# A change to a kernel

A Trainium2 kernel in Tile. Each change is traced through the code before it is run; then its result is given, and at the end why.

## The inputs

From the reference program:

~~~python
D_MODEL = 1024
BATCH = 1
SEQ = 256
DEPTH = 2
EPS = 1e-6
GLA_HEADS = 4
GLA_DK = 128
GLA_DV = 256
GLA_GATE_RANK = 16
GLA_GATE_TAU = 16.0
GLA_CHUNK = 64
GLA_PROJ = GLA_HEADS * (2 * GLA_DK + 2 * GLA_DV) + GLA_GATE_RANK
SWA_HEADS = 16
SWA_KV_HEADS = 4
SWA_GROUP = SWA_HEADS // SWA_KV_HEADS
SWA_HEAD_DIM = 64
SWA_WINDOW = 128
SWA_BLOCK = 128
ROT_DIM = SWA_HEAD_DIM // 4
ROPE_THETA = 500000.0
PEER_HEADS = 8
PEER_N_KEYS = 128
PEER_EXPERTS = PEER_N_KEYS * PEER_N_KEYS
PEER_TOPK = 16
PEER_QDIM = 256
PEER_BLOCK = 128
CHUNK = 64
Q_BLOCK = 128
D_FF = 4 * D_MODEL
A_HEADS = 4
A_DQK = 128
A_DV = D_MODEL // A_HEADS
B_HEADS = 8
B_NOPE = 128
B_ROPE = 64
B_VDIM = D_MODEL // B_HEADS
B_QLORA = 384
B_KVLORA = 256
ROPE_THETA_2 = 10000.0
N_A = DEPTH // 2
N_B = DEPTH - N_A
A_PROJ = A_HEADS * (2 * A_DQK + A_DV) + D_MODEL + 2 * A_HEADS
_drawn_inputs = setup_inputs
def setup_inputs(seed=0):
    out = dict(first_inputs(seed))
    for name, value in second_inputs(seed + 1).items():
        if name != "x":
            out[name + "_2"] = value
    return out
def setup_inputs(seed=0):
    import zlib
    import numpy as np
    out = dict(_drawn_inputs(seed))
    spreads = {}
    factors = {'norm_g': 3.314,
     'gla_b_g2': 4.359,
     'gla_norm_g': 7.062,
     'kv_mod_b': 6.407,
     'kv_norm_g': 8.0,
     'swa_sinks': 8.0,
     'mod_b_2': 2.682,
     'norm_g_2': 3.094,
     'a_head_norm_2': 8.0,
     'b_q_norm_2': 8.0,
     'kv_mod_b_2': 8.0,
     'kv_norm_2': 8.0,
     'kv_lora_norm_2': 8.0}
    for name, (base, spread) in spreads.items():
        noise = np.random.default_rng([zlib.crc32(name.encode()), seed]).standard_normal(out[name].shape)
        drawn = base * np.exp(spread * noise) if base else spread * noise
        out[name] = __import__('jax').numpy.asarray(drawn.astype(out[name].dtype))
    for name, factor in factors.items():
        out[name] = (out[name] * factor).astype(out[name].dtype)
    return out
~~~

## The kernel

This version passes the check below. Parts that the changes do not touch are left out, as marked.

~~~python
from collections import deque
from contextlib import ExitStack
import numpy as np
import concourse.bass as bass
import concourse.tile as tile
from concourse import act_sets, mybir
from concourse._compat import with_exitstack
F32 = mybir.dt.float32
F32R = mybir.dt.float32r
I32 = mybir.dt.int32
U32 = mybir.dt.uint32
AF = mybir.ActivationFunctionType
ALU = mybir.AluOpType
X = mybir.AxisListType.X
PSUM = bass.MemoryType.PSUM
TABLES = {n: i for i, n in enumerate(act_sets.set_names())}
T = 256
D = 1024
KD = D // 128
# ... lines 20 to 42 left out
def _constants():
# ... lines 44 to 48 left out
    def rot(head, half):
# ... lines 50 to 55 left out
    out["rot1"] = rot(64, 8)
    out["rot2"] = rot(64, 32)
    out["cmask"] = (p[:, None] <= f[None, :]) & (p[:, None] // 64 == f[None, :] // 64)
    swa = np.full((128, 384), NEG)
# ... lines 60 to 71 left out
    out["sel"] = sel.reshape(128, 512)
# ... lines 73 to 85 left out
def _om(w):
    k, n = w.shape
    w = w.reshape(k // 128, 128, n // 128, 128)
    return [w[:, :, j].transpose(1, 0, 2).reshape(128, k) for j in range(n // 128)]
def _kom(w):
    k, n = w.shape
    b = w.reshape(k // 128, 128, n // 128, 128).transpose(1, 0, 2, 3).reshape(128, -1)
    return [b[:, i:i + 1024] for i in range(0, b.shape[1], 1024)]
def _km(w):
    return [w[k:k + 128] for k in range(0, w.shape[0], 128)]
def _pad(w, n):
    return np.concatenate([w, np.zeros((w.shape[0], n - w.shape[1]), w.dtype)], 1)
def _weight_chunks(a):
    c = []
    def zipped(*lists):
        return [x for group in zip(*lists) for x in group]
    w = a["gla_w_in"][0]
    c += zipped(_km(w[:, 2048:3072]), _km(w[:, 1024:2048]))
    c += _om(_pad(w[:, 3072:3088], 128))
# ... lines 105 to 111 stand in the diff
        r += [v[:, j] for j in range(128)]
# ... lines 113 to 121 stand in the diff
        heads += [lo, lo + 4]
    wq = a["swa_w_q"][0].reshape(D, 16, 64)[:, heads].reshape(D, D)
    wo = a["swa_w_out"][0].reshape(16, 64, D)[heads].reshape(D, D)
    c += _kom(wq[:, :256]) + _om(wq[:, 256:])
    c += _km(wo)
# ... lines 127 to 138 stand in the diff
    c += _km(w[:, 1024:2048])
    c += _om(np.repeat(w[:, 3072:3080], 32, axis=1))
    c += zipped(_om(w[:, 512:1024]), _om(w[:, :512]))
    og = w[:, 2048:3072].reshape(4, 2, 128, 2, 512).transpose(3, 0, 2, 1, 4)
    c += [og[e, i].reshape(128, 1024) for e in range(2) for i in range(4)]
    c += _km(a["a_w_out_2"][0])
    c += ffn(0)
    wd = a["w_dkv_2"]
    c += _kom(np.concatenate([wd, wd[:, 256:320]], 1))
    c += _kom(a["b_w_qa_2"][0])
    wu = a["w_ukv_2"].reshape(256, 8, 256)
    kn = _om(wu[:, :, :128].reshape(256, 1024))
    c += [np.concatenate(kn[4 * i:4 * i + 4], 1) for i in range(2)]
    c += _km(wu[:, :, 128:].reshape(256, 1024))
    wb = a["b_w_qb_2"][0].reshape(384, 8, 192)
    for j in range(4):
        rope = np.concatenate([wb[:, 2 * j, 128:], wb[:, 2 * j + 1, 128:]], 1)
        c.append(np.concatenate(_om(rope) + _om(wb[:, 2 * j, :128]), 1))
        c += _om(wb[:, 2 * j + 1, :128])
# ... lines 158 to 173 left out
def _mods(base, parts):
    for q in parts:
        MOD_ORDER.extend(range(base + 8 * q, base + 8 * q + 8))
# ... lines 177 to 184 left out
def _mod_tiles(a):
    def rows(w):
        return w.T.reshape(-1, 128, D)
# ... lines 188 to 196 left out
def _columns(a):
    def col(v):
        return np.asarray(v).reshape(-1, 128).T
# ... lines 200 to 214 left out
class Stream:
    RAW, HI, LO = 3, 3, 3
    def __init__(self, k, dram):
        self.k, self.nc, self.dram = k, k.nc, dram
        self.off = [0]
        for w in WIDTHS:
            self.off.append(self.off[-1] + 128 * w)
# ... lines 222 to 226 left out
            t = self.k.wpool.tile([128, 1024], F32, name="wraw", bufs=self.RAW)
# ... lines 228 to 231 left out
    def high(self, upto):
        while self.nh < min(upto, len(WIDTHS)):
            i, w = self.nh, WIDTHS[self.nh]
            t = self.k.wpool.tile([128, 1024], F32R, name="whi", bufs=self.HI)
            self.nc.scalar.copy(t[:, :w], self.raw[i][:, :w])
            self.hi[i] = t
            self.nh += 1
    def low(self, upto):
        while self.nl < min(upto, len(WIDTHS)):
            i, w = self.nl, WIDTHS[self.nl]
            t = self.k.wpool.tile([128, 1024], F32R, name="wlo", bufs=self.LO)
            self.nc.vector.tensor_sub(t[:, :w], self.raw.pop(i)[:, :w], self.hi[i][:, :w].bitcast(F32))
            self.lo[i] = t
            self.nl += 1
    def prepare(self, ahead=0):
        i = self.at + ahead
        self.high(i + self.HI)
        self.low(i + self.LO)
        self.load(i + self.LO + self.RAW)
    def next(self, budget=1400, prepare=True):
        i = self.at
        if prepare:
            self.prepare()
            self.k.pump(budget)
        self.at += 1
        return self.hi.pop(i), self.lo.pop(i)
class Region:
    def __init__(self, ap):
        self.ap, self.at, self.tags = ap, 0, {}
    def tile(self, shape, dtype, name=None, tag=None, bufs=1):
        n = int(np.prod(shape[1:]))
        key = tag or name
        if key not in self.tags:
            self.tags[key] = ([self.cut(n) for _ in range(bufs)], [0])
# ... lines 266 to 271 stand in the diff
        self.at += n
        return t
class Stats:
    def __init__(self, k, pool, dim, n, name=None):
        self.k, self.pool, self.dim, self.n, self.name = k, pool, dim, n, name
        self.seen, self.squares, self.ready, self.first = 0, deque(), deque(), True
        self.ss = k.pw([128, T])
    def add(self, src):
        q = self.pool.tile([128, T], F32, name="sq", tag="sq", bufs=6)
        self.k.nc.scalar.activation(q, src, AF.Square)
        self.squares.append((self.seen, q))
        self.seen += 1
    def pairs(self, lag=0):
        while self.squares and self.squares[0][0] + lag < self.seen:
# ... lines 286 to 294 left out
            self.ready.append((i, q))
    def sums(self):
        while self.ready:
            i, q = self.ready.popleft()
            self.k.nc.tensor.matmul(self.ss, self.k.ones, q, start=self.first, stop=i == self.n - 1,
                                    skip_group_check=True)
            self.first = False
    def close(self):
# ... lines 303 to 306 left out
        r = k.keep.tile([128, T], F32, name="r", tag="r") if self.name is None else \
            self.pool.tile([128, T], F32, name=self.name, tag=self.name)
        nc.scalar.activation(r, self.ss, AF.Ln, scale=1.0 / self.dim, bias=k.eps)
        nc.scalar.activation(r, r, AF.Exp, scale=-0.5)
        return r
class Kernel:
    def __init__(self, ctx, tc, ins, out, dump=None, stop=None):
# ... lines 314 to 317 left out
        self.live = []
# ... lines 319 to 339 left out
        for _ in self.mod_gen or ():
# ... lines 341 to 350 left out
    def col(self, name, i=0, n=1):
        o = COLS[name][0] + i
        return self.cols[:, o:o + n]
# ... lines 354 to 358 left out
    def pw(self, shape):
        return self.psum.tile(shape, F32, name="w", tag="w", bufs=4)
    def pacc(self):
        return [self.psum.tile([128, 512], F32, name="acc", tag="acc", bufs=4) for _ in range(4)]
# ... lines 363 to 371 left out
    def linear(self, out, x, chunk, n=KD, at=0):
        wh, wl = chunk
# ... lines 374 to 376 left out
    def linears(self, outs, x, each=lambda: None):
        n = len(outs)
        for c in range(n):
            wh, wl = self.w.next()
            for i in range(8):
                k, j = divmod(8 * c + i, n)
                s = slice(i * 128, (i + 1) * 128)
                self.mm3(outs[j], (wh[:, s], wl[:, s]), (x[0][:, k], x[1][:, k]), k == 0, k == KD - 1)
            each()
    def accumulate(self, acc, chunk, x, first, last, each=lambda d: None):
        wh, wl = chunk
# ... lines 388 to 393 left out
    def tokens(self, acc, x, chunk, k, first, last):
        wh, wl = chunk
# ... lines 396 to 402 left out
    def mods(self, lo, hi, pool, bufs, ahead=2, each=False, c=None):
        tiles = {}
# ... lines 405 to 414 left out
        if c is not None and not each:
            self.act_c()
        for i in range(lo, hi):
# ... lines 418 to 420 left out
            self.nc.vector.scalar_tensor_tensor(t, t, 1.0, self.cact, op0=ALU.mult, op1=ALU.mult,
                                                accum_out=self.modc[:, n:n + 1])
            if each:
                self.nc.vector.tensor_add(self.modc[:, n:n + 1], self.modc[:, n:n + 1], self.col("modb", n))
            elif n % 8 == 7:
                self.nc.vector.tensor_add(self.modc[:, n - 7:n + 1], self.modc[:, n - 7:n + 1],
                                          self.col("modb", n - 7, 8))
# ... lines 428 to 441 left out
    def rstd(self, pool, srcs, dim, name, between):
        st = Stats(self, pool, dim, len(srcs), name)
        for s in srcs:
            st.add(s)
        between()
        return st.close()
    def x_stats(self, pool, update=lambda d: None):
        st = Stats(self, pool, D, KD)
        for d in range(KD):
            update(d)
            st.add(self.x[:, d])
            if d % 2:
                st.pairs(2)
        self.r = st.close()
    def gain(self, pool, sc, g, name):
        a = pool.tile([128, 8], F32, name=name, tag=name)
        self.nc.vector.scalar_tensor_tensor(a, self.modc[:, sc:sc + 8], 1.0, g, op0=ALU.add,
                                            op1=ALU.mult)
        return a
    def pair(self, pool, n, name, bufs=1):
        return (pool.tile([128, n, T], F32R, name=name + "h", tag=name + "h", bufs=bufs),
# ... lines 463 to 475 stand in the diff
        t = pool.tile([128, T], F32, name="nt", tag="nt", bufs=3)
        nc.vector.scalar_tensor_tensor(t, s, a, r, op0=ALU.mult, op1=ALU.mult)
        if b is None:
            nc.scalar.copy(h[0][:, d], t)
        else:
            nc.scalar.activation(h[0][:, d], t, AF.Identity, bias=b)
        if between is not None:
            between()
        def low():
            hi = h[0][:, d].bitcast(F32)
            if b is None:
                nc.vector.tensor_sub(h[1][:, d], t, hi)
            else:
                nc.vector.scalar_tensor_tensor(h[1][:, d], t, b, hi, op0=ALU.add, op1=ALU.subtract)
        return low
    def xs(self):
        return [self.x[:, d] for d in range(KD)]
    def split(self, pool, src, shape, name, bufs=2):
        h = pool.tile(shape, F32R, name=name + "h", tag=name + "h", bufs=bufs)
        l = pool.tile(shape, F32R, name=name + "l", tag=name + "l", bufs=bufs)
        self.nc.scalar.copy(h, src)
        self.nc.vector.tensor_sub(l, src, h.bitcast(F32))
        return h, l
    def evacuate(self, acc, dst):
        for i, (a, d) in enumerate(zip(acc, dst)):
            (self.nc.vector.tensor_copy if i % 2 else self.nc.scalar.copy)(d, a)
    def add_gated(self, pool, acc, x, g, first=False):
        chunk = self.w.next(prepare=False)
        st = Stats(self, pool, D, KD)
        def each(d):
            self.nc.vector.scalar_tensor_tensor(self.x[:, d], self.part(acc, d), self.modc[:, g + d:g + d + 1],
                                                self.x[:, d], op0=ALU.mult, op1=ALU.add)
            st.add(self.x[:, d])
            if d % 2:
                st.pairs(2)
        self.accumulate(acc, chunk, x, first, True, each)
        self.r = st.close()
    def add_sandwich(self, pool, acc, x, g, gn, last=False):
        nc = self.nc
        gg = pool.tile([128, 8], F32, name="gg", tag="gg")
        nc.vector.tensor_mul(gg, self.modc[:, g:g + 8], gn)
        chunk = self.w.next(prepare=False)
        st = Stats(self, pool, D, KD, "ry")
        def each(d):
            st.add(self.part(acc, d))
            if d % 2:
                st.pairs(2)
        self.accumulate(acc, chunk, x, False, True, each)
        ry = st.close()
        def update(d):
            t = pool.tile([128, T], F32, name="nt", tag="nt", bufs=3)
            nc.vector.scalar_tensor_tensor(t, self.part(acc, d), gg[:, d:d + 1], ry, op0=ALU.mult, op1=ALU.mult)
# ... lines 528 to 543 left out
        nc.vector.tensor_scalar(a, a, self.col(inv), None, op0=ALU.mult)
# ... lines 545 to 560 left out
        nc.scalar.activation(c, a, AF.Sin, scale=0.5)
# ... lines 562 to 566 left out
    def rotate(self, pool, ps, rot, cos, sin, outs, scale=1.0):
        nc = self.nc
        xs = pool.tile([128, T], F32, name="rx", tag="rx", bufs=3)
        nc.scalar.copy(xs, ps)
        yield
        p = self.pw([128, T])
        nc.tensor.matmul(p, rot, xs, start=True, stop=True)
        t = pool.tile([128, T], F32, name="rt", tag="rt", bufs=2)
        nc.vector.tensor_mul(t, p, sin)
        nc.vector.tensor_mul(xs, xs, cos)
        for part, dst in outs:
            nc.vector.tensor_add(dst[part], xs[part], t[part])
        yield
    def run(self):
        nc, tc, ctx = self.nc, self.tc, self.ctx
        self.wpool = ctx.enter_context(tc.tile_pool(name="wpool", bufs=1))
        self.keep = ctx.enter_context(tc.tile_pool(name="keep", bufs=1))
        self.psum = ctx.enter_context(tc.tile_pool(name="psum", bufs=1, space=PSUM))
# ... lines 585 to 591 left out
        self.modc = self.keep.tile([128, 224], F32, name="modc")
# ... lines 593 to 609 left out
    def step(self):
        for g in list(self.live):
            try:
                next(g)
            except StopIteration:
                self.live.remove(g)
    def head_norm(self, P, o, scale, ss):
        junk = P.tile([128, 256], F32, name="junk", tag="junk", bufs=2)
        self.nc.scalar.activation(junk, o, AF.Square, scale=scale, accum_out=ss)
    def head_rstd(self, rr, ss):
        nc = self.nc
        nc.scalar.activation(rr, ss, AF.Ln, scale=1.0 / 256, bias=self.eps)
        nc.scalar.activation(rr, rr, AF.Exp, scale=-0.5)
# ... lines 623 to 654 left out
    def gla(self):
        with self.tc.tile_pool(name="gla", bufs=1, reuse_waits="tile") as P:
            self._gla(P)
    def _gla(self, P):
# ... lines 659 to 663 left out
        for _ in range(3):
# ... lines 665 to 668 left out
        og, acc = [self.pw([128, 512]) for _ in range(4)], self.pacc()
        ga = P.tile([128, 8], F32, name="ga")
        for k in range(KD):
# ... lines 672 to 679 left out
            low = self.normed_tile(P, self.x[:, k], self.r, ga[:, k:k + 1], self.modc[:, k:k + 1], h, k,
# ... lines 681 to 757 left out
        def head(hd):
# ... lines 759 to 793 left out
            self.head_out(o[:, hd], hd, oT, self.col("gla_g", 0, 2))
            yield
        acc = self.pacc()
        starts = {1: [gates(0)], 2: [gates(1)], 6: [head(0)], 7: [head(1)], 8: [head(2)], 9: [head(3)]}
        for n in range(19):
            if n == 7:
                self.mod_rate = 1.75
            if n < 9:
                p = self.pw([128, T])
                self.linear(p, h, w.next())
                if n == 0:
                    nc.scalar.copy(gl, p)
                elif n % 2:
                    nc.scalar.copy(ks[:, n // 2], p)
                else:
                    nc.scalar.activation(qs[:, n // 2 - 1], p, AF.Copy, scale=128.0 ** -0.5)
            elif n < 12:
                self.pump(0)
            else:
                i = n - 12
                self.accumulate(acc, w.next(), (oT[0][:, i], oT[1][:, i]), i == 0, False)
            self.live += starts.get(n, [])
            self.step()
        self.finish_mods()
        self.add_gated(P, acc, (oT[0][:, 7], oT[1][:, 7]), 16)
    def peer(self, l):
        nc, tc, w = self.nc, self.tc, self.w
        base = 48 * l
        with tc.tile_pool(name=f"peer{l}", bufs=1, reuse_waits="tile") as Q:
            AG = Q.tile([128, 128, T], F32, name="AG")
            with tc.tile_pool(name=f"peeru{l}", bufs=1, reuse_waits="tile") as P:
                self._peer_u(P, AG, l, base)
            if l == 0:
                self.late = self.later.enter_context(tc.tile_pool(name="rope1", bufs=1, side="right"))
            with tc.tile_pool(name=f"peerv{l}", bufs=1, reuse_waits="tile") as P:
# ... lines 829 to 831 left out
                for j in range(127):
                    if j == 16 and l == 0:
                        self.rotary = [self.late.tile([128, T], F32, name=n) for n in ("cos", "sin")]
                        scratch = [AG[:, i] for i in range(3)]
                        scratch[0] = scratch[0].bitcast(I32)
                        self.bg.append(self.rope("inv1", *self.rotary, scratch))
                    if j == 2:
                        self.start_mods(mods, 0.62 if l == 0 else 0.5)
                    while ahead < min(128, j + 2):
                        wp[ahead] = self.split(P, AG[:, ahead], [128, T], "W", 3)
                        ahead += 1
                    self.accumulate(acc, w.next(), wp.pop(j), j == 0, False)
                self.finish_mods()
                self.tables("natural_log_exp_and_others")
# ... lines 846 to 855 stand in the diff
        t4 = lambda n, name, dt=F32: Z.tile([128, n], dt, name)
        bhsk = lambda t: t.rearrange("p (b h s k) -> p b h s k", b=2, h=8, s=2)
        sk = t4(256, "sk").rearrange("p (s n) -> p s n", s=2)
        nc.sync.dma_start(sk, self.ins["subkeys"][l])
        V, I, If = bhsk(t4(512, "V")), bhsk(t4(512, "I", U32)), bhsk(t4(512, "If"))
        C = t4(256, "C").rearrange("p (b h k) -> p b h k", b=2, h=8)
        CI = t4(256, "CI", U32).rearrange("p (b h k) -> p b h k", b=2, h=8)
# ... lines 863 to 867 left out
        sm = t4(32, "sm").rearrange("p (n b h) -> p n b h", n=2, b=2)
        gT = P.tile([128, 2, T], F32, name="gT")
        iT = P.tile([128, 2, T], F32, name="iT")
        iota16 = self.iota[:, None, 0:16].to_broadcast([128, 16, 16])
        wide = [128, 16, 16]
        def best(items):
            n = (len(items) and items[0][2].shape[-1]) + 70
# ... lines 875 to 886 left out
        def topk_head(hd):
            yield from best([(V[:, b, hd, s], I[:, b, hd, s], S[:, b, hd, s])
                             for b in range(2) for s in range(2)])
            for b in range(2):
                nc.vector.tensor_tensor(cand[:, b].rearrange("p (a k) -> p a k", a=16),
                                        V[:, b, hd, 0, :, None].to_broadcast(wide),
                                        V[:, b, hd, 1, None, :].to_broadcast(wide), op=ALU.add)
# ... lines 894 to 901 left out
            for n, (s, b) in enumerate(each):
                nc.vector.tensor_tensor(eq[:, n], PA[:, s, b, :, None].to_broadcast(wide), iota16,
                                        op=ALU.is_equal)
            yield 1350
            for n, (s, b) in enumerate(each):
# ... lines 907 to 912 left out
        def topk_end():
# ... lines 914 to 927 left out
            for b in range(2):
# ... lines 929 to 933 left out
                nc.scalar.copy(gT[:, 0, t], p[:, 0])
                nc.scalar.activation(gT[:, 1, t], p[:, 0], AF.Copy, scale=-1.0)
                nc.scalar.copy(iT[:, 0:2, t], p[:, 1:3])
                yield -1
        banks = [a.rearrange("p (u i) -> p u i", u=4) for a in self.pacc()]
        done = {"tiles": 0, "tokens": 0}
        def place():
            iota4 = self.iota[:, None, :].to_broadcast([128, 4, 128])
            made = {}
            for n in range(T // 4 + 2):
                if n >= 2:
                    m, d = n - 2, done["tiles"]
                    dst = AG[:, :, 4 * m:4 * m + 4].rearrange("p i t -> p t i")
# ... lines 947 to 954 left out
                if n < T // 4:
                    o1 = P.tile([128, 4, 128], F32, name="o1", tag="o1", bufs=2)
                    o2 = P.tile([128, 4, 128], F32, name="o2", tag="o2", bufs=2)
                    s = slice(4 * n, 4 * n + 4)
                    nc.vector.tensor_tensor(o1, iota4, iT[:, 0, s, None].to_broadcast([128, 4, 128]),
                                            op=ALU.is_equal)
                    t = 4 * n + 3
                    nc.vector.tensor_scalar(o2[:, 3], self.iota, iT[:, 1, t:t + 1], gT[:, 0, t:t + 1],
                                            op0=ALU.is_equal, op1=ALU.mult)
                    for u in range(3):
                        t = 4 * n + u
                        nc.scalar.activation(o2[:, u], self.iota, AF.Abs, scale=-1.0,
                                             bias=iT[:, 1, t:t + 1])
                    for u in range(3):
                        t = 4 * n + u
                        nc.scalar.activation(o2[:, u], o2[:, u], AF.Relu, scale=gT[:, 1, t:t + 1],
                                             bias=gT[:, 0, t:t + 1])
                    made[n] = (o1, o2)
                yield 1e9
        def query(i, p):
            q = Z.tile([128, T], F32, "q", bufs=3)
            nc.scalar.copy(q, p)
            yield
            ps = self.pw([128, 2, 128])
            for b in range(2):
                nc.tensor.matmul(ps[:, b], q[:, b * 128:(b + 1) * 128], sk[:, i % 2], start=True, stop=True)
            nc.scalar.copy(S[:, :, i // 2, i % 2], ps)
            if i % 2:
                self.bg.append(topk_head(i // 2))
                if i == 15:
# ... lines 985 to 997 stand in the diff
            self.step()
        def evac(j, p):
            n = done["tokens"]
            if n < T:
                nc.scalar.activation(AG[:, j, n:], p[:, n:], AF.Gelu)
            if n:
                ge = P.tile([128, T], F32, name="ge", tag="ge", bufs=2)
                nc.scalar.activation(ge[:, :n], p[:, :n], AF.Gelu)
                nc.vector.tensor_mul(AG[:, j, :n], AG[:, j, :n], ge[:, :n])
            done["tiles"] = j + 1
        prev = None
        for j in range(128):
            if j == 90:
                self.finish(TK)
            if TK not in self.bg and not self.live and PL is not None:
                if next(PL, None) is None:
                    PL = None
            ch = w.next()
            p = self.pw([128, T])
            self.linear(p, h, ch)
            self.step()
            if prev is not None:
# ... lines 1020 to 1022 left out
        for _ in PL or ():
            pass
    def swa(self):
        with self.tc.tile_pool(name="swa", bufs=1, reuse_waits="tile") as P:
            self._swa(P)
        self.later.close()
    def _swa(self, P):
        nc, w = self.nc, self.w
        rot = self.const("rot1", P)
        mask = self.const("swa", P)
        kz = P.tile([128, 4, T], F32, name="kz")
        nc.gpsimd.memset(kz, 0.0)
        vz = P.tile([128, 4, 2, 128], F32, name="vz")
# ... lines 1036 to 1071 stand in the diff
                ps = self.pw([128, 384])
                nc.tensor.matmul(ps[:, 0:128], q[:, 0:128], kz[:, kv + e, 0:128], start=True, stop=True)
                nc.tensor.matmul(ps[:, 128:384], q[:, 128:256], kz[:, kv + e], start=True, stop=True)
                nc.vector.scalar_tensor_tensor(sm[:, e], ps, 0.125, mask, op0=ALU.mult, op1=ALU.add)
            yield from self.softmax(P, sm, st, [self.col("sinks", hd) for hd in heads])
            pT = yield from self.transposed(P, sm)
            po = self.pw([128, T])
            for e in range(2):
                nc.tensor.matmul(po[:, :128], vz[:, kv + e, 0], pT[e][:, 0], start=e == 0, stop=e == 1)
            for e in range(2):
                nc.tensor.matmul(po[:, 128:], vz[:, kv + e, 0], pT[e][:, 1], start=e == 0, stop=False)
                nc.tensor.matmul(po[:, 128:], vz[:, kv + e, 1], pT[e][:, 2], start=False, stop=e == 1)
# ... lines 1084 to 1090 stand in the diff
        acc = self.pacc()
        for n in range(2, 15):
            if n < 8:
                p = self.pw([128, T])
                self.linear(p, h, w.next())
                self.live.append(attend(n, p))
            else:
                i = n - 8
                self.accumulate(acc, w.next(), (oT[0][:, i], oT[1][:, i]), i == 0, False)
            self.step()
        assert not self.live
        self.add_gated(P, acc, (oT[0][:, 7], oT[1][:, 7]), 48 + 16)
    def softmax(self, P, sm, st, sinks):
        nc = self.nc
        rm = st[:, :, 0:3]
        parts = [(e, b, (slice(0, 128), slice(128, 384))[b]) for e in range(2) for b in range(2)]
        nc.vector.tensor_reduce(rm, sm.rearrange("p e (m k) -> p e m k", m=3), axis=X, op=ALU.max)
        nc.vector.tensor_tensor(rm[:, :, 1:2], rm[:, :, 1:2], rm[:, :, 2:3], op=ALU.max)
        if sinks is not None:
            for e in range(2):
                nc.vector.tensor_scalar(rm[:, e, 0:2], rm[:, e, 0:2], sinks[e], None, op0=ALU.max)
            for e in range(2):
                nc.vector.tensor_scalar(st[:, e, 8:10], rm[:, e, 0:2], sinks[e], -1.0, op0=ALU.subtract,
                                        op1=ALU.mult)
        nc.vector.tensor_scalar(st[:, :, 4:6], rm[:, :, 0:2], -1.0, None, op0=ALU.mult)
        yield
        for e, b, s in parts:
            nc.scalar.activation(sm[:, e, s], sm[:, e, s], AF.Exp, bias=st[:, e, 4 + b:5 + b],
                                 accum_out=st[:, e, 6 + b:7 + b])
        if sinks is not None:
            nc.scalar.activation(st[:, :, 8:10], st[:, :, 8:10], AF.Exp)
            nc.vector.tensor_add(st[:, :, 6:8], st[:, :, 6:8], st[:, :, 8:10])
        nc.vector.reciprocal(st[:, :, 10:12], st[:, :, 6:8])
        yield
        for e, b, s in parts:
            nc.scalar.activation(sm[:, e, s], sm[:, e, s], AF.Copy, scale=st[:, e, 10 + b:11 + b])
        yield
    def transposed(self, P, sm):
        nc, out = self.nc, []
        for e in range(2):
            pt = self.pw([128, 3, 128])
            for m in range(3):
                nc.tensor.transpose(pt[:, m], sm[:, e, m * 128:(m + 1) * 128], self.ident)
            t = P.tile([128, 3, 128], F32, name="pT", tag="pT", bufs=4)
            nc.scalar.copy(t, pt)
            out.append(t)
        yield
        return out
    def final_norm(self):
        nc = self.nc
        with self.tc.tile_pool(name="fin", bufs=1, reuse_waits="tile") as P:
            r = self.r
            self.r = None
            def update(d):
                nc.vector.scalar_tensor_tensor(self.x[:, d], self.x[:, d], self.col("final_g", d), r,
                                               op0=ALU.mult, op1=ALU.mult)
            self.x_stats(P, update)
    def mlstm(self):
        self.late = self.later.enter_context(self.tc.tile_pool(name="rope2", bufs=1, side="right"))
        self.rotary = [self.late.tile([128, T], F32, name=n) for n in ("cos", "sin")]
        scratch = [self.late.tile([128, T], d, name=n) for n, d in (("pi", I32), ("a", F32), ("k", F32))]
        with self.tc.tile_pool(name="mlstm", bufs=1, reuse_waits="tile") as P:
            self._mlstm(P, scratch)
    def _mlstm(self, P, scratch):
# ... lines 1155 to 1161 stand in the diff
        nc.gpsimd.memset(reset, 1.0)
        nc.gpsimd.memset(reset[:, :, 0:1], 0.0)
        low = P.tile([128, 4, 64], F32, name="low")
        nc.gpsimd.memset(low, 0.0)
        nc.gpsimd.memset(low[:, :, 0:1], -3.0e38)
        kd = P.tile([128, H, 2, 2, 128], F32, name="kd")
        nc.gpsimd.memset(kd, 0.0)
        qz = P.tile([128, H, 2, 2, 128], F32, name="qz")
# ... lines 1170 to 1193 left out
        oT = self.pair(P, 8, "oT")
        def gates():
            nc.scalar.activation(A, fp, AF.Abs)
            nc.scalar.activation(A, A, AF.Exp, scale=-1.0)
            nc.scalar.activation(A, A, AF.Ln, bias=self.one)
            yield
            nc.vector.scalar_tensor_tensor(flat(fp), flat(fp), 0.0, flat(A), op0=ALU.min, op1=ALU.subtract)
            nc.vector.tensor_tensor_scan(out=flat(B), data0=flat(reset), data1=flat(fp), initial=0.0,
                                         op0=ALU.mult, op1=ALU.add)
            nc.vector.tensor_sub(A, ip, B)
            nc.vector.tensor_tensor_scan(out=flat(M), data0=flat(low), data1=flat(A), initial=-3.0e38,
# ... lines 1205 to 1207 left out
            mb = mp[:, 0:4, None].to_broadcast([128, 4, 64])
            nc.vector.tensor_tensor(M, M, mb, op=ALU.max)
            nc.vector.tensor_tensor(wk, A, M[:, :, 63:64].to_broadcast([128, 4, 64]), op=ALU.subtract)
# ... lines 1211 to 1281 left out
        acc = self.pacc()
        for k in range(KD):
            self.tokens(acc, h, w.next(), k, k == 0, k == KD - 1)
            if k == 0:
                self.start_mods(self.mods(168, 190, P, 4, 3, c="c2"), 0.8)
                self.bg.append(self.rope("inv2", *self.rotary, scratch))
# ... lines 1288 to 1290 left out
        for n in range(10):
            p = self.pw([128, T])
            self.linear(p, h, w.next())
            i = n // 2 - 1
            if n < 2:
                nc.scalar.activation(flat((ip, fp)[n]), p, AF.Identity, bias=self.col("gates_b", n))
            elif n % 2 == 0:
                nc.scalar.copy(ks[:, i], p)
            else:
                nc.scalar.activation(qs[:, i], p, AF.Copy, scale=128.0 ** -0.5)
            if n in starts:
                self.live.append(starts.pop(n))
            self.step()
        for e in range(2):
            acc = [self.psum.tile([128, 512], F32, name="acc", tag="acc", bufs=4) for _ in range(2)]
            for c in range(4):
                wh, wl = w.next()
                for kk in range(2):
                    k, s = 2 * c + kk, slice(512 * kk, 512 * kk + 512)
                    for b in range(2):
                        t = slice(b * 128, (b + 1) * 128)
                        for m, (x, y) in enumerate(((0, wh), (0, wl), (1, wh))):
                            nc.tensor.matmul(acc[b], h[x][:, k, t], y[:, s], start=k == 0 and m == 0,
                                             stop=k == KD - 1 and m == 2, skip_group_check=True)
                n = 10 + 4 * e + c
                if n in starts:
                    self.live.append(starts.pop(n))
                self.step()
# ... lines 1319 to 1322 left out
            self.live += [gated(2 * e), gated(2 * e + 1)]
        acc = self.pacc()
        for i in range(7):
            self.accumulate(acc, w.next(), (oT[0][:, i], oT[1][:, i]), i == 0, False)
            self.step()
        assert not self.live
        self.finish_mods()
        self.add_sandwich(P, acc, (oT[0][:, 7], oT[1][:, 7]), 112 + 16, self.col("norm_g2", 8, 8))
    def ffn(self, l):
        nc, w = self.nc, self.w
# ... lines 1333 to 1352 stand in the diff
                self.accumulate(acc, w.next(), y.popleft(), j == 0, False)
            self.finish_mods()
            self.add_sandwich(P, acc, y.popleft(), base + 40, self.col("norm_g2", 32 * l + 24, 8), l == 1)
    def mla(self):
        with self.tc.tile_pool(name="mla", bufs=1, reuse_waits="tile") as P:
            self._mla(P)
        self.later.close()
    def _mla(self, P):
        nc, w = self.nc, self.w
        rot = self.const("rot2", P)
        mask = self.const("mla", P)
        kr = P.tile([128, 2, T], F32, name="kr")
# ... lines 1365 to 1377 stand in the diff
        self.step()
        st = Stats(self, P, 256, 2, "rk")
        for i in range(2):
            st.add(ck[:, i])
# ... lines 1382 to 1388 stand in the diff
            nc.scalar.copy(qa[:, i], outs[i])
            st.add(qa[:, i])
        kn = P.tile([128, 8, T], F32, name="kn")
        for i in range(2):
            ch = w.next()
            for j in range(4):
                p = self.pw([128, T])
                self.linear(p, cn, ch, 2, 2 * j)
# ... lines 1397 to 1403 stand in the diff
            self.tokens(acc, cn, w.next(), k, k == 0, k == 1)
        self.evacuate(acc, [v[:, b, 512 * e:512 * e + 512] for b in range(2) for e in range(2)])
        oT = self.pair(P, 8, "oT")
        scale = 192.0 ** -0.5
        def attend(j, p, q2):
            qr = P.tile([128, T], F32, name="qr", tag="qr", bufs=3)
            yield from self.rotate(P, p, rot, cos, sin, [(slice(0, 128), qr)])
            sm = P.tile([128, 2, 384], F32, name="sm", tag="sm", bufs=4)
            st = P.tile([128, 2, 12], F32, name="st", tag="st", bufs=4)
            for e in range(2):
                hd = 2 * j + e
                ps = self.pw([128, 384])
                nc.tensor.matmul(ps[:, 0:128], q2[:, e, 0:128], kn[:, hd, 0:128], start=True, stop=False)
                nc.tensor.matmul(ps[:, 0:128], qr[:, 0:128], kr[:, e, 0:128], start=False, stop=True)
                nc.tensor.matmul(ps[:, 128:384], q2[:, e, 128:256], kn[:, hd], start=True, stop=False)
                nc.tensor.matmul(ps[:, 128:384], qr[:, 128:256], kr[:, e], start=False, stop=True)
                nc.vector.scalar_tensor_tensor(sm[:, e], ps, scale, mask, op0=ALU.mult, op1=ALU.add)
            yield from self.softmax(P, sm, st, None)
            pT = yield from self.transposed(P, sm)
            for e in range(2):
                hd = 2 * j + e
                s = slice(hd * 128, (hd + 1) * 128)
                po = self.pw([128, T])
                nc.tensor.matmul(po[:, :128], v[:, 0, s], pT[e][:, 0], start=True, stop=True)
                nc.tensor.matmul(po[:, 128:], v[:, 0, s], pT[e][:, 1], start=True, stop=False)
                nc.tensor.matmul(po[:, 128:], v[:, 1, s], pT[e][:, 2], start=False, stop=True)
                nc.scalar.copy(oT[0][:, hd], po)
                nc.vector.tensor_sub(oT[1][:, hd], po, oT[0][:, hd].bitcast(F32))
            yield
        for j in range(4):
            q2 = P.tile([128, 2, T], F32, name="q2", tag="q2", bufs=3)
            ch = w.next()
            pr = self.pw([128, T])
            self.linear(pr, qn, ch, 3, 0)
            p = self.pw([128, T])
            self.linear(p, qn, ch, 3, 3)
            self.live.append(attend(j, pr, q2))
            self.step()
            nc.scalar.copy(q2[:, 0], p)
            p = self.pw([128, T])
            self.linear(p, qn, w.next(), 3, 0)
            nc.scalar.copy(q2[:, 1], p)
            self.step()
        acc = self.pacc()
        for j in range(7):
            self.accumulate(acc, w.next(), (oT[0][:, j], oT[1][:, j]), j == 0, False)
            self.step()
        assert not self.live
        self.add_sandwich(P, acc, (oT[0][:, 7], oT[1][:, 7]), 160 + 16, self.col("norm_g2", 40, 8))
# ... lines 1453 to 1482 left out
~~~

## The check

Each version is built for the chip and then run in the instruction-level simulator with its race detector on. The run must end, and the outputs must be finite and agree with the reference within bounds. A version can fail by a data race, a semaphore race, a deadlock, NaN or inf, wrong values, a read of memory that it has not written, or a refusal by the build. The simulator fills memory that was never written with NaN and refuses most reads of bytes that still belong to an earlier tile. Tile gives a tile its slot at its first write; tiles of one tag take their slots in the order in which the code first writes them, while other ready work may be reordered; a deadlock over slots is found when the kernel is built.

## Change 1, to the kernel above

~~~diff
--- before.py
+++ after.py
@@ -105,7 +105,7 @@
     c += zipped(_om(w[:, 512:1024]), _om(w[:, :512]))
     c += _km(a["gla_w_out"][0])
     def peer(l):
-        r = _kom(a["peer_w_q"][l][:, :256]) + _om(a["peer_w_q"][l][:, 256:])
+        r = _kom(a["peer_w_q"][l][:, :384]) + _om(a["peer_w_q"][l][:, 384:])
         u = a["peer_u"][l].reshape(128, 128, 8, 128)
         v = a["peer_v"][l].reshape(128, 128, 1024)
         r += [u[:, j].transpose(2, 1, 0).reshape(128, 1024) for j in range(128)]
@@ -113,9 +113,7 @@
         return r
     c += peer(0)
     kv = a["kv_w"]
-    vw = kv[:, 256:].reshape(2, 4, 128, 256)
-    c += [vw[i].transpose(1, 0, 2).reshape(128, 1024) for i in range(2)]
-    c += _kom(kv[:, :256])
+    c += _kom(kv)
     heads = []
     for j in range(8):
         lo = 8 * (j // 4) + j % 4
@@ -127,12 +125,12 @@
     c += peer(1)
     def ffn(l):
         w1 = a["ffn_w1_2"][l]
-        r = _kom(w1[:, :256])
+        r = _kom(w1[:, :384])
         w1 = _om(w1)
         w2 = _km(a["ffn_w2_2"][l])
         for j in range(32):
-            if j + 2 < 32:
-                r.append(w1[j + 2])
+            if j + 3 < 32:
+                r.append(w1[j + 3])
             r.append(w2[j])
         return r
     w = a["a_w_in_2"][0]
@@ -266,6 +264,8 @@
         tiles, at = self.tags[key]
         at[0] += 1
         t = tiles[at[0] % bufs]
+        if len(shape) == 3:
+            t = t.rearrange("p (a b) -> p a b", a=shape[1])
         return t if dtype == F32 else t.bitcast(dtype)
     def cut(self, n):
         t = self.ap[:, self.at:self.at + n]
@@ -463,13 +463,34 @@
                 pool.tile([128, n, T], F32R, name=name + "l", tag=name + "l", bufs=bufs))
     def normed(self, pool, srcs, r, a, b, name):
         nc = self.nc
-        h = self.pair(pool, len(srcs), name) if isinstance(name, str) else name
+        n = srcs.shape[1]
+        h = self.pair(pool, n, name) if isinstance(name, str) else name
         late = None
-        for d, s in enumerate(srcs):
-            late = self.normed_tile(pool, s, r, a[:, d:d + 1], None if b is None else b[:, d:d + 1], h, d, late)
-            if d == 3:
+        def low(s, f):
+            nc.vector.tensor_sub(h[1][:, s], f, h[0][:, s].bitcast(F32))
+        d = 0
+        for m in (1, 1, 2, 2, 2):
+            m = min(m, n - d)
+            if m <= 0:
+                break
+            s = slice(d, d + m)
+            u = pool.tile([128, 2, T], F32, name="nu", tag="nu", bufs=2)[:, :m]
+            f = pool.tile([128, 2, T], F32, name="nf", tag="nf", bufs=3)[:, :m]
+            nc.vector.tensor_tensor(u, srcs[:, s], r[:, None, :].to_broadcast([128, m, T]), op=ALU.mult)
+            for i in range(m):
+                k = d + i
+                if b is None:
+                    nc.scalar.activation(f[:, i], u[:, i], AF.Copy, scale=a[:, k:k + 1])
+                else:
+                    nc.scalar.activation(f[:, i], u[:, i], AF.Identity, scale=a[:, k:k + 1], bias=b[:, k:k + 1])
+            nc.scalar.copy(h[0][:, s], f)
+            if late is not None:
+                low(*late)
+            late = (s, f)
+            d += m
+            if d == 4 and n == KD:
                 self.w.prepare()
-        late()
+        low(*late)
         return h
     def normed_tile(self, pool, s, r, a, b, h, d, between=None):
         nc = self.nc
@@ -846,10 +867,10 @@
                 self.add_gated(P, acc, wp.pop(127), base + 40)
     def _peer_u(self, P, AG, l, base):
         nc, w = self.nc, self.w
-        R = Region(AG[:, 0:8].rearrange("p a t -> p (a t)"))
+        R = Region(AG[:, 0:10].rearrange("p a t -> p (a t)"))
         a = self.gain(P, base + 32, self.col("norm_g", 16 * l + 8, 8), "pa")
         h = self.pair(P, KD, "h")
-        self.normed(R, self.xs(), self.r, a, self.modc[:, base + 24:base + 32], h)
+        self.normed(R, self.x, self.r, a, self.modc[:, base + 24:base + 32], h)
         tail = AG[:, 90:128].rearrange("p a t -> p (a t)")
         S = tail[:, 0:4096].rearrange("p (b h s n) -> p b h s n", b=2, h=8, s=2)
         Z = Region(tail[:, 4096:])
@@ -985,13 +1006,13 @@
                     self.bg.append(TK)
             yield
         TK, PL = topk_end(), place()
-        outs = [self.pw([128, T]) for _ in range(2)]
+        outs = [self.pw([128, T]) for _ in range(3)]
         self.linears(outs, h)
         self.tables("gelu_and_others")
         for i, p in enumerate(outs):
             self.live.append(query(i, p))
             self.step()
-        for i in range(2, 16):
+        for i in range(3, 16):
             p = self.pw([128, T])
             self.linear(p, h, w.next(1800))
             self.live.append(query(i, p))
@@ -1036,36 +1057,34 @@
         nc.gpsimd.memset(vz, 0.0)
         a1 = self.gain(P, 104, self.col("kv_norm_g", 0, 8), "ka")
         a2 = self.gain(P, 56, self.col("norm_g", 16, 8), "qa")
-        hk = self.normed(P, self.xs(), self.r, a1, self.modc[:, 96:104], "hk")
-        pv = self.pw([128, 2, T])
+        hk = self.normed(P, self.x, self.r, a1, self.modc[:, 96:104], "hk")
+        outs = [self.pw([128, T]) for _ in range(4)]
+        self.linears(outs, hk)
+        h = self.normed(P, self.x, self.r, a2, self.modc[:, 48:56], "h")
+        cos, sin = self.rotary
         for i in range(2):
-            wh, wl = w.next()
-            for kk in range(4):
-                k = 4 * i + kk
-                s = slice(kk * 256, (kk + 1) * 256)
+            self.live.append(self.rotate(P, outs[i], rot, cos, sin, [(slice(0, 64), kz[:, 2 * i]),
+                                                                     (slice(64, 128), kz[:, 2 * i + 1])]))
+        self.step()
+        vs = P.tile([128, 2, T], F32, name="vs")
+        for i in range(2):
+            nc.scalar.copy(vs[:, i], outs[2 + i])
+        def values():
+            for i in range(2):
+                p = self.pw([128, 2, 128])
                 for b in range(2):
-                    t = slice(b * 128, (b + 1) * 128)
-                    for n, (x, y) in enumerate(((hk[0], wh), (hk[0], wl), (hk[1], wh))):
-                        nc.tensor.matmul(pv[:, b], x[:, k, t], y[:, s],
-                                         start=k == 0 and b == 0 and n == 0, stop=k == KD - 1 and n == 2,
-                                         skip_group_check=True)
-        h = self.normed(P, self.xs(), self.r, a2, self.modc[:, 48:56], "h")
-        outs = [self.pw([128, T]) for _ in range(2)]
-        self.linears(outs, hk)
-        cos, sin = self.rotary
-        for g in range(4):
-            c = 64 * (g % 2)
-            nc.scalar.copy(vz[:, g, :, c:c + 64], pv[:, :, g * 64:(g + 1) * 64])
-        for i, p in enumerate(outs):
-            self.live.append(self.rotate(P, p, rot, cos, sin, [(slice(0, 64), kz[:, 2 * i]),
-                                                               (slice(64, 128), kz[:, 2 * i + 1])]))
-        self.step()
+                    nc.tensor.transpose(p[:, b], vs[:, i, b * 128:(b + 1) * 128], self.ident)
+                for g in range(2):
+                    c = slice(64 * g, 64 * g + 64)
+                    nc.scalar.copy(vz[:, 2 * i + g, :, c], p[:, :, c])
+                yield
+        self.live.append(values())
         oT = self.pair(P, 8, "oT")
         def attend(j, p):
             q = P.tile([128, T], F32, name="q", tag="q", bufs=4)
             yield from self.rotate(P, p, rot, cos, sin, [(slice(0, 128), q)])
-            sm = P.tile([128, 2, 384], F32, name="sm", tag="sm", bufs=4)
-            st = P.tile([128, 2, 12], F32, name="st", tag="st", bufs=4)
+            sm = P.tile([128, 2, 384], F32, name="sm", tag="sm", bufs=5)
+            st = P.tile([128, 2, 12], F32, name="st", tag="st", bufs=5)
             kv = 2 * (j // 4)
             heads = (8 * (j // 4) + j % 4, 8 * (j // 4) + j % 4 + 4)
             for e in range(2):
@@ -1084,7 +1103,7 @@
             nc.scalar.copy(oT[0][:, j], po)
             nc.vector.tensor_sub(oT[1][:, j], po, oT[0][:, j].bitcast(F32))
             yield
-        outs = [self.pw([128, T]) for _ in range(2)]
+        outs = [self.psum.tile([128, T], F32, name="acc", tag="acc", bufs=4) for _ in range(2)]
         self.linears(outs, h, self.step)
         self.live += [attend(j, outs[j]) for j in range(2)]
         self.step()
@@ -1155,7 +1174,7 @@
         nc, w = self.nc, self.w
         H = 4
         a = self.gain(P, 120, self.col("norm_g2", 0, 8), "ma")
-        h = self.normed(P, self.xs(), self.r, a, self.modc[:, 112:120], "h")
+        h = self.normed(P, self.x, self.r, a, self.modc[:, 112:120], "h")
         cmask = self.const("cmask", P)
         sel = self.const("sel", P)
         reset = P.tile([128, 4, 64], F32, name="reset")
@@ -1333,20 +1352,20 @@
         base = 112 + 48 * l
         with self.tc.tile_pool(name=f"ffn{l}", bufs=1, reuse_waits="tile") as P:
             a = self.gain(P, base + 32, self.col("norm_g2", 32 * l + 16, 8), "fa")
-            h = self.normed(P, self.xs(), self.r, a, self.modc[:, base + 24:base + 32], "h")
+            h = self.normed(P, self.x, self.r, a, self.modc[:, base + 24:base + 32], "h")
             def square(p):
                 z = P.tile([128, T], F32, name="z", tag="z", bufs=2)
                 nc.scalar.activation(z, p, AF.Relu)
                 nc.vector.tensor_mul(z, z, z)
-                return self.split(P, z, [128, T], "y", 3)
-            outs = [self.pw([128, T]) for _ in range(2)]
+                return self.split(P, z, [128, T], "y", 4)
+            outs = [self.pw([128, T]) for _ in range(3)]
             self.linears(outs, h)
             y = deque(square(p) for p in outs)
             acc = self.pacc()
             for j in range(31):
                 if j == 1 and l == 0:
                     self.start_mods(self.mods(190, 224, P, 5, 4, c="c2"), 0.62)
-                if j + 2 < 32:
+                if j + 3 < 32:
                     p = self.pw([128, T])
                     self.linear(p, h, w.next())
                     y.append(square(p))
@@ -1365,13 +1384,13 @@
         nc.gpsimd.memset(kr, 0.0)
         a1 = self.gain(P, 216, self.col("kv_norm2", 0, 8), "ka")
         a2 = self.gain(P, 168, self.col("norm_g2", 32, 8), "qa")
-        hk = self.normed(P, self.xs(), self.r, a1, self.modc[:, 208:216], "hk")
+        hk = self.normed(P, self.x, self.r, a1, self.modc[:, 208:216], "hk")
         outs = [self.pw([128, T]) for _ in range(3)]
         self.linears(outs, hk)
         ck = P.tile([128, 2, T], F32, name="ck")
         for i in range(2):
             nc.scalar.copy(ck[:, i], outs[i])
-        h = self.normed(P, self.xs(), self.r, a2, self.modc[:, 160:168], "h")
+        h = self.normed(P, self.x, self.r, a2, self.modc[:, 160:168], "h")
         cos, sin = self.rotary
         self.live.append(self.rotate(P, outs[2], rot, cos, sin, [(slice(0, 64), kr[:, 0]),
                                                                  (slice(64, 128), kr[:, 1])]))
@@ -1382,7 +1401,7 @@
         outs = [self.pw([128, T]) for _ in range(2)] + [self.pacc()[0][:, :T]]
         self.linears(outs, h, self.step)
         rk = st.close()
-        cn = self.normed(P, [ck[:, i] for i in range(2)], rk, self.col("kv_lora", 0, 2), None, "cn")
+        cn = self.normed(P, ck, rk, self.col("kv_lora", 0, 2), None, "cn")
         qa = P.tile([128, 3, T], F32, name="qa3")
         st = Stats(self, P, 384, 3, "rq")
         for i in range(3):
@@ -1397,7 +1416,7 @@
                 nc.scalar.copy(kn[:, 4 * i + j], p)
             if i == 0:
                 rq = st.close()
-                qn = self.normed(P, [qa[:, i] for i in range(3)], rq, self.col("b_q_norm", 0, 3), None, "qn")
+                qn = self.normed(P, qa, rq, self.col("b_q_norm", 0, 3), None, "qn")
         v = P.tile([128, 2, D], F32, name="v")
         acc = self.pacc()
         for k in range(2):
~~~

### Trace

1. The hunks, in order.
- `peer(l)` packs: three query tiles go through `_kom`, 13 through `_om`.
- `kv`: one `_kom(kv)` replaces two value chunks plus two key chunks.
- `ffn` packs: first three w1 tiles by `_kom`, then `w1[j + 3]`.
- `Region.tile`: 3-D shapes get a view.
- `normed`: takes a tensor, works on groups, new tags `nu` (2 slots) and `nf` (3 slots), with scale and bias on ScalarE.
- `_peer_u`: scratch grows to `AG[:, 0:10]`; three query outputs in tag `w`.
- `_swa`: four outputs in `w`, new tile `vs`, generator `values`, `sm`/`st` 5 slots, first two query outputs in tag `acc`.
- `_mlstm`, `ffn`, `_mla`: new `normed` calls; ffn has three outputs and `y` 4 slots.

2. Weight order, peer. `_kom` of [1024, 384] gives 8*3*128 = 3072 columns, so three chunks of 1024. `linears` with n=3 uses `divmod(8 * c + i, n)`: c=0,i=0 gives k=0,j=0; c=1,i=0 gives block 8, k=2,j=2; c=2,i=7 gives block 23, k=7,j=2. `_kom` lays blocks k-major with j inside, the same order. Then `range(3, 16)` takes 13 chunks, and `_om` of the remaining 1664 columns gives 13. The total is 16 as before.

3. Weight order, kv. The old hunk viewed `kv[:, 256:]` as 256 columns, so kv is [1024, 512], and `_kom` gives four chunks. `linears(outs, hk)` with n=4 reads four; then `linears(outs, h, ...)` reads the two of `_kom(wq[:, :256])`. The count 4 equals the old 2+2, so later chunks do not shift.

4. Weight order, ffn. Three packed chunks, then for j=0 `w1[3]`, `w2[0]`; for j=28 `w1[31]`, `w2[28]`; for j=29 to 31 only w2. The kernel guards with `j + 3 < 32` and calls `linear` before `accumulate`; `w2[31]` goes to `add_sandwich`. Both sides walk the same list.

5. `normed` groups. For n=8, m is 1,1,2,2,2 and d becomes 1,2,4,6,8, with `prepare` at d=4. For n=3 m is 1,1,1, then 0 breaks; for n=2 it is 1,1. Every d is covered. `prepare` was not reached for n=2 or 3 before either, since d==3 did not occur.

6. Does a slot cycle appear in `nf`? Group g's `f` is last read by `low(*late)` in group g+1. Group g+3 reuses the slot, and that read has already been emitted. `u` of group g is read by its own activations, and two slots suffice. `late` carries its own slice and its own tile, so no late binding of `s` or `f` can swap them.

7. Values in `normed`. u = x*r, f = a*u + b with `scale=a[:, k:k + 1]` and `bias=b[:, k:k + 1]`, hi = f as F32R, lo = f − hi. The Trainium skill's ScalarE page gives `func(scale * in + bias)` with per-partition [128,1] operands, so both columns are legal. `AF.Copy` with a scale column also stands in `softmax`. The result is the same function as before, apart from rounding.

8. Region space: `nu` is 2*512 and `nf` 3*512 floats, 2560 in all, exactly 10*256. Do the view changes upset `Z`? The printed users are `t4`, with `[128, n]`, and `q`, also 2-D, so they skip the branch. Lines 863 to 867 are not printed.

9. Does AG row 8 or 9 clash with a later write? `evac` writes `AG[:, j, n:]` after `linear(p, h, ch)`, which reads h, which follows the scratch reads. Both are accesses to the single tile AG, whose overlaps Tile orders. The tail begins at row 90. No clash.

10. Peer `w` slots: three outputs hold three of four. Step 1 copies p0 to q; in step 2 query 0 takes the fourth slot for `ps`, and query 1 copies p1; in step 3 query 1's `ps` finds p0's slot released. At most two live queries rotate through three `q` slots. Closed by `nc.scalar.copy(q, p)` being emitted ahead of each new allocation.

11. SWA with all four `w` slots held: who else could ask for one inside `linears`? The pump runs background generators. `_swa` starts none; `finish_mods` ran in the value phase, and the printed rope lines work on `scratch`, not PSUM. The previous statistics tile was read by `close`. After `linears`, the first `step` copies outs[0] and outs[1] into `rx`, and `nc.scalar.copy(vs[:, i], outs[2 + i])` frees the rest, all before the next `pw`. So no cycle.

12. Who writes vz before attention reads it? `linears(outs, h, self.step)` runs two steps. In the first, both rotations fill kz and `values` does i=0; in the second, i=1. Attention is appended afterwards, and reaches its kz read in its third advance.

13. V layout. outs[2+i] is channel × token; the transpose of a 128-token block puts token on partitions and 128 channels on columns. Channels 64g..64g+63 belong to head 2i+g. `vz[:, 2 * i + g, :, c]` gets `p[:, :, c]`, [128,2,64], and the old code stored the same head at column 64*(g%2). The unwritten half remains the memset zero. Two transposes share a bank: their starts clear bits, not data, by the skill's PSUM page, and nothing accumulates there.

14. Tag `acc` in SWA: two outputs take two slots; both are copied to `rx` in attend's first advance, long before n=8 first writes `pacc()`. Eight banks in all (4+4) as before. Attend timing is unchanged: attend 7 starts at n=7 and stops on its eighth advance at n=14, so `assert not self.live` holds; `values` stopped in the step before n=2.

15. ffn slots: y holds three, the fourth is made at j=0, and y0's accumulate is emitted before j=1 makes the fifth. Four slots suffice. `z` is local to `square`. Mods start only at j==1, after the three `w` outputs are consumed.

16. MLA: `ck` and `qa` are [128,2,T] and [128,3,T] tiles, so `srcs.shape[1]` is 2 and 3; every part is written before its `normed`. Growth is about 10 KiB for `nu`+`nf` in MLA and mLSTM, about 15 in SWA. MLA's printed tiles come to roughly 137 KiB, plus 36 for the weights and some 20 for kept and rope tiles: below about 208 KiB. The mLSTM total cannot be formed from what is printed.

17. No fault follows from the printed lines. The riskiest new access is the four-output hold of tag `w` in `_swa`; it closes with the `rx` and `vs` copies emitted before any further `pw`. Residual doubt lies in unseen space totals and the unseen `Z` tiles. The forecast is that this version should pass.

Verdict before the run: it passes the check (chance of passing: 85 in 100).

### Result

The version passed the check.

## Why change 1 passed

A near version deadlocked:

~~~text
DeadlockException: Deadlock detected!
Tile sm_13058 (needed by I-13063, InstTensorScalarPtr from kernel.py::1094) is waiting for a slot of tag 'sm' (without tag= or offset=, a tile's tag is its name) of pool 'swa' (bufs=4); all of that tag's slots are held by sm_12870, sm_12887, sm_12904, sm_12982.
Tile wraw_13089 (needed by I-13090, InstDMACopy from kernel.py::227) is waiting for a slot of tag 'wraw' (without tag= or offset=, a tile's tag is its name) of pool 'wpool' (bufs=3); all of that tag's slots are held by wraw_12844, wraw_12935, wraw_13013.
[cut]
~~~

From that version to this one:

~~~diff
--- before.py
+++ after.py
@@ -121,5 +121,5 @@
     wq = a["swa_w_q"][0].reshape(D, 16, 64)[:, heads].reshape(D, D)
     wo = a["swa_w_out"][0].reshape(16, 64, D)[heads].reshape(D, D)
-    c += _kom(wq[:, :384]) + _om(wq[:, 384:])
+    c += _kom(wq[:, :256]) + _om(wq[:, 256:])
     c += _km(wo)
     c += peer(1)
@@ -1084,6 +1084,6 @@
             q = P.tile([128, T], F32, name="q", tag="q", bufs=4)
             yield from self.rotate(P, p, rot, cos, sin, [(slice(0, 128), q)])
-            sm = P.tile([128, 2, 384], F32, name="sm", tag="sm", bufs=4)
-            st = P.tile([128, 2, 12], F32, name="st", tag="st", bufs=4)
+            sm = P.tile([128, 2, 384], F32, name="sm", tag="sm", bufs=5)
+            st = P.tile([128, 2, 12], F32, name="st", tag="st", bufs=5)
             kv = 2 * (j // 4)
             heads = (8 * (j // 4) + j % 4, 8 * (j // 4) + j % 4 + 4)
@@ -1104,10 +1104,10 @@
             nc.vector.tensor_sub(oT[1][:, j], po, oT[0][:, j].bitcast(F32))
             yield
-        outs = [self.psum.tile([128, T], F32, name="acc", tag="acc", bufs=4) for _ in range(3)]
+        outs = [self.psum.tile([128, T], F32, name="acc", tag="acc", bufs=4) for _ in range(2)]
         self.linears(outs, h, self.step)
-        self.live += [attend(j, outs[j]) for j in range(3)]
+        self.live += [attend(j, outs[j]) for j in range(2)]
         self.step()
         acc = self.pacc()
-        for n in range(3, 15):
+        for n in range(2, 15):
             if n < 8:
                 p = self.pw([128, T])
~~~

The place most easily broken is the slot count of tag `sm` in `_swa`. An attend first writes `sm` in its third advance and last reads it in its sixth, in the transposes of `transposed`.

The near version started attends 0, 1 and 2 together with `bufs=4`. Their third advance falls at n=4; attend 3's falls at n=5 and takes the fourth slot. Attend 4 needs a fifth at n=6, but attends 0 to 2 reach their sixth advance only at n=7. The message fits: `sm_13058` waits while `sm_12870`, `sm_12887`, `sm_12904` and `sm_12982` hold all four. The message is cut, so the rest of the cycle is only likely: attend 4's score tiles keep `w` slots that the releasing transposes need, and the `wraw` wait follows behind.

Here `for j in range(2)` starts two. They reach the sixth advance at n=6, and `step` runs them before attend 4's third advance in the same step. At most four `sm` tiles are then held, and `bufs=5` leaves one spare. Both lines differ between these two versions. The kernel before the change passed with two starters and `bufs=4`, so the start count alone serves this tag. Five slots alone would also serve `sm` by count, but three starters would then write six `pT` tiles at n=7 against its `bufs=4`, so that version is not vouched for (not run). That slots are given in code order comes from the check's description; release after the last access is Tile's rule, and the message shows a new tile waiting while older ones hold their slots.

On a chip. No chip run of this version is shown, and a pass in the simulator leaves that open.

The trace in hindsight. The trace never counted the live tiles of `st` or of `sm`, and `sm` is the tag that broke the near version; step 1 lists "5 slots" and no later step returns to it. Step 14 came nearest with "Attend timing is unchanged", true for two starters, and its count of attend 7 to n=14 is right.

Step 16 is false: "about 15 in SWA". `nu` and `nf` add 10 KiB, `vs` 2, the fifth `sm` and `st` about 3.1, but the three `nt` slots of 3 KiB leave that pool, so growth is about 12.1 KiB.

Step 16's "some 20 for kept and rope tiles" is a guess, and step 8's `Z` users rest partly on left-out lines. The pass settles both doubts for the build. The `w` hold of step 11 recounts correctly.

To carry over. When a change alters how many generators start together, count for each tag the tiles between first write and last read, step by step, and check that the oldest release is emitted before the write that needs its slot.
